# A change to a kernel

A Trainium2 kernel in Tile. Each change is traced through the code before it is run; then its result is given, and at the end why.

## The inputs

From the reference program:

~~~python
D_MODEL = 1024
BATCH = 1
SEQ = 512
DEPTH = 2
D_MIX = D_MODEL
D_S5 = D_MIX // 2
S5_GROUP = 16
S5_GROUPS = D_S5 // S5_GROUP
S5_STATE = 64
DT_MIN = 0.001
DT_MAX = 0.1
D_GLA = D_MIX - D_S5
GLA_HEADS = 4
GLA_DV = D_GLA // GLA_HEADS
GLA_DK = GLA_DV // 2
GLA_KDIM = GLA_HEADS * GLA_DK
GLA_GATE_RANK = 16
GLA_GATE_NORM = 16.0
GLA_CHUNK = 64
D_IN = D_S5 + 2 * GLA_KDIM + 2 * D_GLA + GLA_GATE_RANK
D_FF = 256 * (-(-(8 * D_MODEL) // (3 * 256)))
EPS = 1e-6
kernel_name = "hymba_s5_gla_hybrid_trunk"
_drawn_inputs = setup_inputs
def setup_inputs(seed: int = 0) -> dict:
    key = jax.random.key(seed)
    ks = jax.random.split(key, 22)
    n_idx = jnp.arange(S5_STATE, dtype=jnp.float32)
    lam_im = jnp.broadcast_to(jnp.pi * n_idx, (DEPTH, S5_GROUPS, S5_STATE))
    return {
        'x': _normal(ks[0], (BATCH, SEQ, D_MODEL), 1.0),
        'norm_mix': 1.0 + _normal(ks[1], (DEPTH, D_MODEL), 0.02),
        'w_in': _normal(ks[2], (DEPTH, D_MODEL, D_IN), D_MODEL ** -0.5),
        's5_lam_re': -0.5 + _normal(ks[3], (DEPTH, S5_GROUPS, S5_STATE), 0.01),
        's5_lam_im': lam_im + _normal(ks[4], (DEPTH, S5_GROUPS, S5_STATE), 0.01),
        's5_b_re': _normal(ks[5], (DEPTH, S5_GROUPS, S5_STATE, S5_GROUP), (2 * S5_GROUP) ** -0.5),
        's5_b_im': _normal(ks[6], (DEPTH, S5_GROUPS, S5_STATE, S5_GROUP), (2 * S5_GROUP) ** -0.5),
        's5_c_re': _normal(ks[7], (DEPTH, S5_GROUPS, S5_GROUP, S5_STATE), S5_STATE ** -0.5),
        's5_c_im': _normal(ks[8], (DEPTH, S5_GROUPS, S5_GROUP, S5_STATE), S5_STATE ** -0.5),
        's5_d': _normal(ks[9], (DEPTH, D_S5), 1.0),
        's5_log_step': jax.random.uniform(ks[10], (DEPTH, S5_GROUPS), jnp.float32,
                                          minval=math.log(DT_MIN), maxval=math.log(DT_MAX)),
        's5_w_glu': _normal(ks[11], (DEPTH, D_S5, D_S5), D_S5 ** -0.5),
        's5_b_glu': _normal(ks[12], (DEPTH, D_S5), 0.02),
        's5_out_norm': 1.0 + _normal(ks[13], (DEPTH, D_S5), 0.02),
        'gla_w_gate': _normal(ks[14], (DEPTH, GLA_GATE_RANK, GLA_KDIM), GLA_GATE_RANK ** -0.5),
        'gla_b_gate': _normal(ks[15], (DEPTH, GLA_KDIM), 0.1),
        'gla_out_norm': 1.0 + _normal(ks[16], (DEPTH, D_GLA), 0.02),
        'w_out': _normal(ks[17], (DEPTH, D_MIX, D_MODEL), D_MIX ** -0.5),
        'norm_ffn': 1.0 + _normal(ks[18], (DEPTH, D_MODEL), 0.02),
        'w_ffn_in': _normal(ks[19], (DEPTH, D_MODEL, 2 * D_FF), D_MODEL ** -0.5),
        'w_ffn_out': _normal(ks[20], (DEPTH, D_FF, D_MODEL), D_FF ** -0.5),
        'norm_final': 1.0 + _normal(ks[21], (D_MODEL,), 0.02),
    }
def setup_inputs(seed=0):
    import zlib
    import numpy as np
    out = dict(_drawn_inputs(seed))
    spreads = {}
    factors = {'s5_lam_re': 8.0,
     's5_b_glu': 7.353,
     's5_out_norm': 3.119,
     'gla_out_norm': 5.718,
     'norm_ffn': 3.112,
     'norm_final': 2.749}
    for name, (base, spread) in spreads.items():
        noise = np.random.default_rng([zlib.crc32(name.encode()), seed]).standard_normal(out[name].shape)
        drawn = base * np.exp(spread * noise) if base else spread * noise
        out[name] = __import__('jax').numpy.asarray(drawn.astype(out[name].dtype))
    for name, factor in factors.items():
        out[name] = (out[name] * factor).astype(out[name].dtype)
    return out
~~~

## The kernel

This version passes the check below. Parts that the changes do not touch are left out, as marked.

~~~python
import math
from contextlib import ExitStack
import numpy as np
import concourse.bass as bass
import concourse.tile as tile
from concourse import mybir
from concourse._compat import with_exitstack
F32 = mybir.dt.float32
F32R = mybir.dt.float32r
U32 = mybir.dt.uint32
AF = mybir.ActivationFunctionType
ALU = mybir.AluOpType
P = 128
L = 512
DM = 1024
KD = DM // P
DEPTH = 2
D_IN = 2064
DFF = 2816
NFF = DFF // P
EPS = 1e-6
NCH = 8
TS = 4
CS = 16
NB = 4
UB = 8
WARM = 9
AUXG = (1, 2)
NFULL = KD - 2
HL = L // 2
halfs = (slice(0, HL), slice(HL, L))
FIN_ORDER = (1, 0, 2, 3)
FIN_POOL = ((1, 0),)
FIN_SOLO = ((1, 1),)
FIN_ACT = ((1, 3),)
GLU_MID = 1
NORM_AT = 3
POOL_W = (17,)
FF_PARTS = (3, 4, 5, 5, 5)
O_Q, O_K, O_V, O_G, O_R = 512, 768, 1024, 1536, 2048
SMALL = {}
# ... lines 42 to 48 left out
NSMALL = _off
NHEAD = SMALL["wgate"][0]
NROT = 16 + P // 16
CONST = {}
# ... lines 53 to 56 left out
NCONST = _off
NCST = NCONST - NROT
def ff_plan():
    parts = []
    n0 = 0
    for n in FF_PARTS:
        parts.append(list(range(n0, n0 + n)))
        n0 += n
    return parts
def out_order(kk):
    order = []
    head = [(n, k) for n in range(2) for k in kk[:-1]] + [(n, kk[-1]) for n in range(2)]
    order += head
    for n in range(2, KD):
        order += [(n, k) for k in kk]
    return order
TAIL = [("glu", n) for n in range(4)] + [("s5", n) for n in range(KD)] + [("gla", n) for n in range(KD)]
def block_order():
# ... lines 75 to 84 left out
    for what, n in TAIL:
        if what == "glu":
            order += [("glu", k, n * P) for k in range(4)]
        else:
            order += [("out", 4 * (what == "gla") + k, n * P) for k in range(4)]
    parts = ff_plan()
    def ff_in(j):
        r = []
        for base in (0, DFF):
            r += [("fin", k, base + j * P) for k in range(KD)]
        return r
    for i, part in enumerate(parts):
        order += [b for j in (part if i == 0 else part[1:]) for b in ff_in(j)]
        if i + 1 < len(parts):
            order += ff_in(parts[i + 1][0])
        order += [("fout", k, n * P) for n, k in out_order(part)]
    return order
ORDER = block_order()
BIDX = {b: i for i, b in enumerate(ORDER)}
NUNIT = len(ORDER) // UB
assert NUNIT * UB == len(ORDER) == len(BIDX)
class Weights:
    LOOK = 2
    def __init__(self, tc, pool, src):
        self.tc, self.nc, self.pool, self.src = tc, tc.nc, pool, src
        self.raw, self.split = {}, {}
        self.next_raw = self.next_split = 0
    def load(self, upto):
        while self.next_raw <= min(upto, DEPTH * NUNIT - 1):
            u = self.next_raw
            t = self.pool.tile([P, UB * P], F32, tag="raw", name=f"raw{u}", bufs=2)
            self.raw[u] = t
            self.next_raw += 1
            self.nc.sync.dma_start(t, self.src[u])
    def head(self):
        raw = self.raw.pop(0)
        hi = self.pool.tile([P, UB * P], F32R, tag="whi", name="whi0", bufs=3)
        lo = self.pool.tile([P, UB * P], F32R, tag="wlo", name="wlo0", bufs=3)
        self.split[0] = (hi, lo)
        self.next_split = 1
        for a, b in ((0, 2), (2, 8)):
            s = slice(a * P, b * P)
            self.nc.scalar.copy(hi[:, s], raw[:, s])
            self.nc.vector.tensor_tensor(lo[:, s], raw[:, s], hi[:, s].bitcast(F32), op=ALU.subtract)
            yield
    def ensure(self, u):
        while self.next_split <= min(u + self.LOOK, DEPTH * NUNIT - 1):
            v = self.next_split
            self.load(v + 1)
            raw = self.raw.pop(v)
            hi = self.pool.tile([P, UB * P], F32R, tag="whi", name=f"whi{v}", bufs=3)
            lo = self.pool.tile([P, UB * P], F32R, tag="wlo", name=f"wlo{v}", bufs=3)
            self.nc.scalar.copy(hi, raw)
            with self.tc.high_priority():
                (self.nc.gpsimd if v in POOL_W else self.nc.vector).tensor_tensor(lo, raw, hi.bitcast(F32), op=ALU.subtract)
            self.split[v] = (hi, lo)
            self.next_split += 1
            self.split.pop(v - 6, None)
    def tick(self):
        if self.at % UB == UB - 1:
            self.ensure(self.at // UB + 1)
    def get(self, l, blk, width=1):
        b = BIDX[blk]
        u = l * NUNIT + b // UB
        s = (b % UB) * P
        self.ensure(u)
        self.at = l * NUNIT * UB + b + width - 1
        hi, lo = self.split[u]
        return hi[:, s:s + width * P], lo[:, s:s + width * P]
@with_exitstack
def tile_trunk(
    ctx: ExitStack,
    tc: tile.TileContext,
    xt: bass.AP,
    wst: bass.AP,
    wr: bass.AP,
    small: bass.AP,
    s5l: bass.AP,
    s5bc: bass.AP,
    const: bass.AP,
    out: bass.AP,
):
    nc = tc.nc
    PS = bass.MemoryType.PSUM
    cp = ctx.enter_context(tc.tile_pool(name="cp", bufs=1))
    wp = ctx.enter_context(tc.tile_pool(name="wp", bufs=1))
    ap = ctx.enter_context(tc.tile_pool(name="ap", bufs=1))
    pp = ctx.enter_context(tc.tile_pool(name="pp", bufs=1, space=PS))
    NACT = 47
    def act(name, dt=F32, shape=(P, L)):
        return ap.tile(list(shape), dt, tag="act", name=name, bufs=NACT)
    def psum(name, tag="mm"):
        return pp.tile([P, L], F32, tag=tag, name=name, bufs=4)
    W = Weights(tc, wp, wst)
    xall = cp.tile([P, NHEAD + KD * L], F32, name="xall")
    xT = [xall[:, NHEAD + k * L:NHEAD + (k + 1) * L] for k in range(KD)]
    cst = cp.tile([P, NCST], F32, name="cst")
    sml = [cp.tile([P, NSMALL], F32, name=f"sml{l}") for l in range(DEPTH)]
    lam = cp.tile([P, 3, DEPTH, 16], F32, name="lam")
    cidx_t = cp.tile([P, NROT], F32, name="cidx_t")
    ones = cp.tile([P, P], F32, name="ones")
    bias = cp.tile([P, 4], F32, name="bias")
    b_eps, b_one, b_hpi = bias[:, 0:1], bias[:, 1:2], bias[:, 2:3]
    loaded = [None]
    def table(name):
        if loaded[0] != name:
            nc.scalar.preload_act_table_set(name)
            loaded[0] = name
    GELU = "gelu_apprx_tanh_and_others"
    LNEXP, SILU = "natural_log_exp_and_others", "silu_and_others"
    def startup():
        table(LNEXP)
        raw0 = wp.tile([P, UB * P], F32, tag="raw", name="raw0", bufs=2)
        W.raw[0], W.next_raw = raw0, 1
        def load_x(k0, k1):
            a, b = (NHEAD + k0 * L if k0 else 0), NHEAD + k1 * L
            nc.sync.dma_start(xall[:, a:b], xt[:, a:b])
        def load_w(a, b):
            nc.sync.dma_start(raw0[:, a * P:b * P], wst[0][:, a * P:b * P])
        load_x(0, 1)
        load_w(0, 2)
        load_x(1, 2)
        load_w(2, 8)
        load_x(2, 4)
        W.load(1)
        load_x(4, 6)
        load_x(6, 8)
        nc.sync.dma_start(lam, s5l)
        wr_load(0)
        nc.sync.dma_start(cidx_t, const[:, CONST["cidx"][0]:CONST["cidx"][1]])
        nc.sync.dma_start(sml[0][:, NHEAD:], small[0][:, NHEAD:])
        nc.vector.memset(ones, 1.0)
        warm = psum("warm", "aux")
        for _ in range(WARM):
            nc.tensor.matmul(warm[:, 0:P], ones, ones, start=True, stop=True)
        nc.vector.memset(bias[:, 0:1], EPS)
        nc.vector.memset(bias[:, 1:2], 1.0)
        nc.vector.memset(bias[:, 2:3], math.pi / 2)
    def C(n):
        a, b = CONST[n]
        return cst[:, a:b]
    def S(l, n):
        a, b = SMALL[n]
        if l == 0 and b <= NHEAD:
            return xall[:, a:b]
        return sml[l][:, a:b]
    Wk = cp.tile([P, 16, 2, P], F32, name="Wk")
    Vx = cp.tile([P, 16, 2, TS, 2, 16], F32, name="Vx")
    Tz = cp.tile([P, 16, P], F32, name="Tz")
    cosT = cp.tile([P, 16, P], F32, name="cosT")
    sinT = cp.tile([P, 16, P], F32, name="sinT")
    M, A, SB = ALU.mult, ALU.add, ALU.subtract
    RND = 1.5 * 2.0 ** 23
    NS = DEPTH * 16
    sp = {}
    def prep_small():
        v = nc.vector
        def st(n):
            sp[n] = cp.tile([P, NS], F32, name=f"sp_{n}")
            return sp[n]
        tmp = act("sptmp")
        cnt = [0]
        def tm():
            i = cnt[0] % 16
            cnt[0] += 1
            return tmp[:, NS * i:NS * i + NS]
        def tt(o, a, b, op):
            v.tensor_tensor(o, a, b, op=op)
        lr, li, ls = (lam[:, i].rearrange("p a b -> p (a b)") for i in range(3))
        step, dl, th, mag = tm(), tm(), tm(), tm()
        mag4 = st("mag4")
        nc.scalar.activation(step, ls, AF.Exp)
        tt(dl, lr, step, M)
        tt(th, li, step, M)
        nc.scalar.activation(mag, dl, AF.Exp)
        nc.scalar.activation(mag4, dl, AF.Exp, scale=float(TS))
        kk, r0, ab, sn, cs = tm(), tm(), tm(), tm(), tm()
        v.tensor_scalar(kk, th, 1.0 / (2 * math.pi), RND, op0=M, op1=A)
        v.tensor_scalar(kk, kk, -RND, None, op0=A)
        c1 = 6.28125
        c2 = float(np.float32(np.round((2 * math.pi - c1) * 2.0 ** 22) / 2.0 ** 22))
        c3 = 2 * math.pi - c1 - c2
        v.scalar_tensor_tensor(r0, kk, -c1, th, op0=M, op1=A)
        v.scalar_tensor_tensor(r0, kk, -c2, r0, op0=M, op1=A)
        v.scalar_tensor_tensor(r0, kk, -c3, r0, op0=M, op1=A)
        PIF = 3.1415925
        v.tensor_scalar(r0, r0, PIF, -PIF, op0=ALU.min, op1=ALU.max)
        rho, rk, rhi, rlo = tm(), tm(), st("rhi"), st("rlo")
        v.tensor_scalar(rho, r0, TS / (2 * math.pi), None, op0=M)
        v.tensor_scalar(rk, rho, RND, -RND, op0=A, op1=A)
        tt(rho, rho, rk, SB)
        v.tensor_scalar(rhi, rho, 192.0, -192.0, op0=A, op1=A)
# ... lines 277 to 301 left out
        def cmul(n, x, y):
            r, i = st(f"a{n}r"), st(f"a{n}i")
            xr, xi, yr, yi = sp[f"a{x}r"], sp[f"a{x}i"], sp[f"a{y}r"], sp[f"a{y}i"]
            tt(r, xr, yr, M)
            tt(t1, xi, yi, M)
            tt(r, r, t1, SB)
            tt(i, xr, yi, M)
            tt(t1, xi, yr, M)
            tt(i, i, t1, A)
# ... lines 311 to 314 left out
    def bcast(a, shape, axis):
        return a.unsqueeze(axis).to_broadcast(list(shape))
    def spv(n, l):
        return sp[n][:, 16 * l:16 * l + 16]
    g3 = [P, 16, 16]
    def v3(t, i=0):
        return t[:, 256 * i:256 * i + 256].rearrange("p (a b) -> p a b", a=16)
    def v4(t):
        return t.rearrange("p (a b) -> p a b", a=4)
    def prep_load(l, blks=None):
        bcs = []
        for i in range(2):
            t = act(f"bc{l}{i}")
            nc.sync.dma_start(t, s5bc[l][:, 2 * i:2 * i + 2].rearrange("p a b -> p (a b)"))
            bcs.append(t)
        return bcs, *(blks or blocks(l))
    def blocks(l):
        return zeros(f"bk{l}"), zeros(f"ck{l}")
    def zeros(name):
        r = []
        for i in range(2):
            t = act(f"{name}{i}")
            nc.gpsimd.memset(t, 0.0)
            r.append(t)
        return r
    def blk4(t):
        return t.rearrange("p (a b c) -> p a b c", a=16, b=2)
    def cplx(e, l, xr, xi, yr, yi, dst_r, dst_i, conj=False):
        ta, tb = act(f"pt{l}"), act(f"pt{l}")
        u = [v3(ta, 0), v3(ta, 1), v3(tb, 0), v3(tb, 1)]
# ... lines 345 to 348 left out
        for o, a, b in dst_r(u[0], u[1]):
            e.tensor_tensor(o, a, b, op=A if conj else SB)
        for o, a, b in dst_i(u[2], u[3]):
            if conj:
                e.tensor_tensor(o, b, a, op=SB)
            else:
                e.tensor_tensor(o, a, b, op=A)
    def halves(t):
        def f(a, b):
            return [
                (t[64 * g:64 * g + 64, :, g, :], a[64 * g:64 * g + 64], b[64 * g:64 * g + 64])
                for g in range(2)
            ]
        return f
    def prep_w(l, e, pl):
# ... lines 364 to 373 left out
        def to_w(t, part, d):
            for q in range(4):
                nc.vector.transpose(
                    Wk[32 * d:32 * d + 32, :, part, 32 * q:32 * q + 32], t[32 * q:32 * q + 32]
                )
        def flat(t):
            return t.rearrange("p a b -> p (a b)")
# ... lines 381 to 385 left out
        for n in (2, 3, 1):
            w = ws[n]
            for t in w:
                nc.gpsimd.memset(t, 0.0)
            if n > 1:
                cplx(nc.gpsimd, l, bbr, bbi, spv(f"a{n}r", l), spv(f"a{n}i", l),
                     halves(blk4(w[0])), halves(blk4(w[1])))
        to_w(bk[0], 0, 3)
# ... lines 394 to 402 left out
    def prep_v(l, e, pl):
# ... lines 404 to 410 left out
        for n in (1, 2, 3, 4):
            cplx(e, l, cr, nci, spv(f"a{n}r", l), spv(f"a{n}i", l),
                 halves(Vx[:, :, 0, n - 1]), halves(Vx[:, :, 1, n - 1]), conj=True)
            yield
        idd = act(f"idd{l}")
# ... lines 416 to 423 left out
        ps = psum(f"kt{l}", "aux")
        for j in range(4):
            c = slice(j * P, j * P + 32), slice(j * P + 32, (j + 1) * P)
            for part in range(2):
                for b in range(NB):
                    pr = 4 * b + j
                    q = slice(32 * pr, 32 * pr + 32)
                    nc.tensor.matmul(
                        ps[32 * b:32 * b + 32, c[0]], bk[part][:, q], ck[part][:, q],
                        start=(part == 0), stop=(part == 1),
                    )
            for part in range(2):
                for b in range(NB):
                    pr = 4 * b + j
                    nc.tensor.matmul(
                        ps[32 * b:32 * b + 32, c[1]], bk[part][:, 32 * pr:32 * pr + 32],
                        Vx[:, pr, part, 0:3].rearrange("p a b c -> p (a b c)"),
# ... lines 441 to 457 left out
        def v16(t):
            return t[:, 0:16 * NROT].rearrange("p (a b) -> p a b", a=16)
        cidx = bcast(cidx_t, sh, 1)
        f, k, g = act(f"rf{l}"), act(f"rk{l}"), act(f"rg{l}")
        v = nc.vector
        n = 16 * NROT
        v.tensor_tensor(v16(f), cidx, bcast(sp["rhi"][:, sl], sh, 2), op=M)
        v.tensor_scalar(k[:, 0:n], f[:, 0:n], RND, -RND, op0=A, op1=A)
        v.tensor_tensor(f[:, 0:n], f[:, 0:n], k[:, 0:n], op=SB)
        v.tensor_tensor(v16(g), cidx, bcast(sp["rlo"][:, sl], sh, 2), op=M)
        v.tensor_tensor(f[:, 0:n], f[:, 0:n], g[:, 0:n], op=A)
        v.tensor_scalar(k[:, 0:n], f[:, 0:n], RND, -RND, op0=A, op1=A)
        v.tensor_tensor(f[:, 0:n], f[:, 0:n], k[:, 0:n], op=SB)
        yield
        table(SILU)
        nc.scalar.activation(k[:, 0:n], f[:, 0:n], AF.Abs)
        nc.scalar.activation(g[:, 0:n], f[:, 0:n], AF.Sin, scale=6.283185)
        nc.scalar.activation(k[:, 0:n], k[:, 0:n], AF.Sin, scale=-6.283185, bias=b_hpi)
        yield
        for b in range(NB):
            so = slice(4 * b, 4 * b + 4)
            full = [P, 4, P // 16, 16]
            def fine(t):
                return v16(t)[:, so, 0:16].unsqueeze(2).to_broadcast(full)
            def coarse(t):
                return v16(t)[:, so, 16:NROT].unsqueeze(3).to_broadcast(full)
            def tv(t):
                return t.rearrange("p a (x y) -> p a x y", y=16)
            t = act(f"rt{l}{b}")
            tw = t.rearrange("p (a x y) -> p a x y", a=4, y=16)
            co, si = tv(cosT[:, so]), tv(sinT[:, so])
            e.tensor_tensor(co, coarse(k), fine(k), op=M)
            e.tensor_tensor(tw, coarse(g), fine(g), op=M)
            e.tensor_tensor(co, co, tw, op=SB)
            e.tensor_tensor(si, coarse(g), fine(k), op=M)
            e.tensor_tensor(tw, coarse(k), fine(g), op=M)
            e.tensor_tensor(si, si, tw, op=A)
            yield
    def mm3(ps, whi, wlo, xh, xl, start, stop):
        nc.tensor.matmul(ps, whi, xh, start=start, stop=False)
        nc.tensor.matmul(ps, whi, xl, start=False, stop=False)
        nc.tensor.matmul(ps, wlo, xh, start=False, stop=stop)
    def split(name, src, gain=None, eng=nc.vector):
        hi, lo = act(name + "h", F32R), act(name + "l", F32R)
        if gain is None:
            nc.scalar.copy(hi, src)
            eng.tensor_tensor(lo, src, hi.bitcast(F32), op=ALU.subtract)
        else:
            nc.scalar.activation(hi, src, AF.Copy, scale=gain)
            nc.vector.scalar_tensor_tensor(
                lo, src, gain, hi.bitcast(F32), op0=ALU.mult, op1=ALU.subtract
            )
        return hi, lo
    class SumSq:
        def __init__(self, name):
            self.acc, self.name, self.eng = None, name, nc.gpsimd
        def add(self, src, scale=1.0):
            t = act(f"sq_{self.name}")
            nc.scalar.activation(t, src, AF.Square, scale=scale)
            if self.acc is None:
                self.acc = t
            else:
                self.eng.tensor_tensor(self.acc, self.acc, t, op=ALU.add)
    def rstd_of(sq, n, name, sq2=None):
        ps = psum(f"ss_{name}", "aux")
        nc.tensor.matmul(ps, ones, sq, start=True, stop=sq2 is None)
        if sq2 is not None:
            nc.tensor.matmul(ps, ones, sq2, start=False, stop=True)
        r = act(f"rs_{name}")
        table(LNEXP)
        nc.scalar.activation(r, ps, AF.Ln, scale=1.0 / n, bias=b_eps)
        nc.scalar.activation(r, r, AF.Exp, scale=-0.5)
        return r
    class XPrep:
        def __init__(self, l, which):
            self.h, self.l, self.gain = {}, {}, S(l, which)
            self.ss = SumSq(f"x{l}{which}")
        def split(self, k):
            self.h[k], self.l[k] = split(f"x{k}", xT[k], self.gain[:, k:k + 1])
        def add(self, k):
            self.split(k)
            self.ss.add(xT[k])
    wrs, wraw = {}, {}
    def wr_load(l):
        wraw[l] = act(f"wrr{l}", F32, (P, KD, 16))
        nc.sync.dma_start(wraw[l], wr[l])
    def r_weights(l):
        raw = wraw.pop(l)
        t = wrs[l] = cp.tile([P, KD, 32], F32, tag="wrs", name=f"wrs{l}")
        nc.gpsimd.memset(t[:, :, 16:32], 0.0)
        nc.vector.tensor_tensor(t[:, :, 0:16], raw, bcast(S(l, "nmix"), [P, KD, 16], 2), op=M)
    def ntc(t):
        return t.rearrange("p (n t c) -> p n t c", n=NCH, t=TS)
    def nct(t):
        return t.rearrange("p (n c t) -> p n t c", n=NCH, t=TS)
    def mix(l, xp, nxt, bg):
        def dense(blkf, name, tag="mm", at=None):
            ps = psum(name, tag)
            for k in range(KD):
                hi, lo = W.get(l, blkf(k))
                mm3(ps, hi, lo, xp.h[k], xp.l[k], k == 0, k == KD - 1)
                if at and k in at:
                    at[k]()
            W.tick()
            flush()
            return ps
        late = []
        region = ExitStack()
        def flush():
            while late:
                late.pop(0)()
        wr_s = wrs[l]
        R = {}
        def norm():
            rstd = R["rstd"] = rstd_of(xp.ss.acc, DM, f"mix{l}")
            pt = psum(f"rc{l}", "aux")
            for m in range(4):
                nc.tensor.matmul(
                    pt[:, m:m + 1], xp.ss.acc[:, m * P:(m + 1) * P], ones[:, 0:1],
                    start=True, stop=True,
                )
            rcol = R["rcol"] = cp.tile([P, 4], F32, tag="rcol", name=f"rcol{l}")
            table(LNEXP)
            nc.scalar.activation(rcol, pt[:, 0:4], AF.Ln, scale=1.0 / DM, bias=b_eps)
            nc.scalar.activation(rcol, rcol, AF.Exp, scale=-1.0)
        def unit_rows():
            rU = R["rU"] = act(f"rU{l}", F32, (P, P))
            rv = ntc(R["rstd"])
            for t in range(TS):
                h = slice(32 * t, 32 * t + 32)
                nc.vector.tensor_copy(rU[h].rearrange("p (n c) -> p n c", n=NCH), rv[h, :, t, :])
        U = {}
        def pair(b0, b1, name):
            ps = [psum(f"{name}{i}") for i in range(2)]
            for i, k in [(i, k) for k in range(KD) for i in range(2)]:
                hi, lo = W.get(l, (b0, b1)[i](k))
                mm3(ps[i], hi, lo, xp.h[k], xp.l[k], k == 0, k == KD - 1)
            return ps
        def u_pair():
            ps = pair(lambda k: ("in", k, 0), lambda k: ("in", k, P), f"u{l}")
            r_tile()
            def stats():
                norm()
                with tc.high_priority():
                    nc.vector.tensor_tensor(R["r"], R["psr"], R["rstd"], op=M)
                unit_rows()
                if l == 0:
                    bg()
                u_evac(0, ps[0])
                W.LOOK = 2
            if l == 0:
                W.LOOK = 1
            ps2 = dense(lambda k: ("in", k, 2 * P), f"u{l}2", at={NORM_AT: stats})
            gate_a(0)
            gate_a(1)
            u_copy(1, ps[1])
            gate_c(0)
            gate_c(1)
            u_scale(1)
            u_evac(2, ps2)
        def u_tile(b, mid=None):
            ps = dense(lambda k: ("in", k, b * P), f"u{l}{b}")
            if mid is not None:
                mid()
            u_copy(b, ps)
            if l == 0:
                bg()
            u_scale(b)
        def u_evac(b, ps):
            u_copy(b, ps)
            u_scale(b)
        def u_scale(b):
            nc.vector.tensor_tensor(U[b], U[b], bcast(R["rU"], [P, 4, P], 1), op=M)
        def u_copy(b, ps):
            u = act(f"U{l}{b}", F32, (P, 4, P))
            pv = ntc(ps)
            for j in range(4):
                for t in range(TS):
                    nc.scalar.copy(
                        u[32 * t:32 * t + 32, j].rearrange("p (n c) -> p n c", n=NCH),
                        pv[32 * j:32 * j + 32, :, t, :],
                    )
            U[b] = u
        def r_tile():
            psr = R["psr"] = psum(f"r{l}")
            for k0 in (0, 4):
                for j in range(4):
                    k = k0 + j
                    nc.tensor.matmul(
                        psr[32 * j:32 * j + 32], wr_s[:, k], xT[k], start=(k0 == 0), stop=(k0 == 4),
                    )
            R["r"] = act(f"rsb{l}")
        E, dec, qd, ki, ke = {}, {}, {}, {}, {}
        cums = {}
        def gate_a(hp):
            ps = psum(f"gt{l}{hp}", "aux")
            a = SMALL["wgate"][0] + hp * P
            nc.tensor.matmul(ps, sml[l][:, a:a + P], R["r"], start=True, stop=True)
            bg_ = S(l, "bgate")[:, hp:hp + 1]
            ab, mn = act(f"ab{l}{hp}"), act(f"mn{l}{hp}")
# ... lines 658 to 664 left out
        def gate_c(hp):
            ab, mn = cums[hp]
            cum = ab
            with tc.high_priority():
                nc.vector.tensor_tensor(mn, mn, ab, op=SB)
                nc.vector.tensor_tensor_scan(cum, C("reset"), mn, 0.0, M, A)
                cv = cum.rearrange("p (n s) -> p n s", n=NCH)
                nc.vector.tensor_tensor(
                    mn.rearrange("p (n s) -> p n s", n=NCH), cv[:, :, 63:64].to_broadcast([P, NCH, 64]), cv,
                    op=SB,
                )
        def gate_b(hp):
            cum, mn = cums.pop(hp)
            e, ei, ee = act(f"E{l}{hp}"), act(f"Ei{l}{hp}"), act(f"Ee{l}{hp}")
            table(LNEXP)
            nc.scalar.activation(ntc(e), nct(cum), AF.Exp, scale=1.0 / 16)
            nc.scalar.activation(ntc(ei), nct(cum), AF.Exp, scale=-1.0 / 16)
            nc.scalar.activation(ntc(ee), nct(mn), AF.Exp, scale=1.0 / 16)
            d = dec[hp] = cp.tile([P, NCH], F32, tag=f"dec{hp}", name=f"dec{l}{hp}")
            nc.vector.tensor_copy(d, e.rearrange("p (n s) -> p n s", n=NCH)[:, :, 63])
            E[hp] = (e, ei, ee)
        def q_tile(hp, mid=None):
            ps = dense(lambda k: ("in", k, O_Q + hp * P), f"q{l}{hp}")
            if mid is not None:
                mid()
            e = E[hp][0]
            nc.vector.scalar_tensor_tensor(e, ps, 0.125, e, op0=M, op1=M)
            qz = [act(f"qz{l}{hp}{i}", F32, (P, 4, 2, 64)) for i in range(2)]
            for i in range(2):
                hf = slice(i * L // 2, (i + 1) * L // 2)
                for d in range(2):
                    r = slice(64 * d, 64 * d + 64)
                    nc.gpsimd.memset(qz[i][r, :, 1 - d], 0.0)
                    nc.vector.tensor_tensor(
                        qz[i][r, :, d], e[r, hf].rearrange("p (n t) -> p n t", n=4),
# ... lines 700 to 702 left out
        def k_tile(hp):
            ps = dense(lambda k: ("in", k, O_K + hp * P), f"k{l}{hp}")
            _, ei, ee = E[hp]
            nc.vector.tensor_tensor(ei, ps, ei, op=M)
            nc.vector.tensor_tensor(ee, ps, ee, op=M)
            ki[hp], ke[hp] = ei, ee
        rot = {}
        def s5_fwd(b):
            ps = [psum(f"x{l}{b}{i}", "aux") for i in range(2)]
            for part in range(2):
                for j in range(4):
                    nc.tensor.matmul(
                        ps[part][:, j * P:(j + 1) * P], Wk[:, 4 * b + j, part], U[b][:, j],
                        start=True, stop=True,
                    )
            co = cosT[:, 4 * b:4 * b + 4].rearrange("p a b -> p (a b)")
# ... lines 719 to 724 left out
            v.tensor_tensor(a3, ps[1], co, op=M)
            pe = nc.gpsimd
            pe.tensor_tensor(a1, a1, a2, op=A)
            pe.tensor_tensor(a3, a3, a4, op=SB)
# ... lines 729 to 737 left out
        def s5_back(b):
# ... lines 739 to 741 left out
            sr, sm = act(f"sr{l}{b}"), act(f"sm{l}{b}")
            nc.gpsimd.memset(v4(sr)[:, :, 0:1], 0.0)
            nc.gpsimd.memset(v4(sm)[:, :, 0:1], 0.0)
            v.tensor_tensor(a1, a2, co, op=M)
            v.tensor_tensor(a3, a4, si, op=M)
            pe = nc.gpsimd
            pe.tensor_tensor(
                v4(sr)[:, :, 1:P], v4(a1)[:, :, 0:P - 1], v4(a3)[:, :, 0:P - 1], op=SB
# ... lines 750 to 755 left out
            sst5[b] = (sr, sm)
        y, yh = {}, {}
        def s5_y(b):
            sr, sm = sst5.pop(b)
            ps = psum(f"y{l}{b}", "aux")
            for j in range(4):
                o = ps[:, j * P:(j + 1) * P]
                pr = 4 * b + j
                cs = slice(j * P, (j + 1) * P)
                nc.tensor.matmul(o, Tz[:, pr], U[b][:, j], start=True, stop=False)
                for part, s_ in ((0, sr), (1, sm)):
                    nc.tensor.matmul(
                        o, Vx[:, pr, part].rearrange("p a b c -> p (a b c)"), s_[:, cs],
                        start=False, stop=(part == 1),
                    )
            t_ = y[b] = act(f"y{l}{b}")
# ... lines 772 to 781 left out
        def v_tiles(mid):
            flush()
            vps = [psum(f"v{l}{m}") for m in range(4)]
            for k in range(KD):
                hi, lo = W.get(l, ("in", k, O_V), 4)
                for m in range(4):
                    ms = slice(m * P, (m + 1) * P)
                    nc.tensor.matmul(vps[m], xp.h[k][:, ms], hi, start=(k == 0), stop=False)
                    nc.tensor.matmul(vps[m], xp.h[k][:, ms], lo, start=False, stop=False)
                    nc.tensor.matmul(vps[m], xp.l[k][:, ms], hi, start=False, stop=(k == KD - 1))
                if k < KD - 1:
                    W.tick()
                for f in mid.get(k, ()):
                    f()
            for m in range(4):
                t = act(f"v{l}{m}")
                if m % 2:
                    nc.vector.tensor_scalar(t, vps[m], R["rcol"][:, m:m + 1], None, op0=M)
                else:
                    nc.scalar.mul(t, vps[m], R["rcol"][:, m:m + 1])
                v_sb.append(t)
            W.tick()
        keT, Sst, upds = [], [], {}
        def ke_t(hp):
            ps = psum(f"kT{l}{hp}", "aux")
            for m in range(4):
                ms = slice(m * P, (m + 1) * P)
                nc.tensor.transpose(ps[:, ms], ke[hp][:, ms], C("ident"))
            t = act(f"keT{l}{hp}")
            nc.scalar.copy(t, ps)
            keT.append(t)
        def upd_a(hp):
            sst = [act(f"sst{l}{hp}{i}", F32, (P, 4, P)) for i in range(2)]
            Sst.append(sst)
            ups = [psum(f"up{l}{hp}{par}") for par in range(2)]
            for n in range(NCH - 1):
                tk = slice(64 * (n % 2), 64 * (n % 2) + 64)
                for e in range(2):
                    nc.tensor.matmul(
                        ups[n % 2][64 * e:64 * e + 64, (n // 2) * P:(n // 2 + 1) * P],
                        keT[hp][tk, (n // 2) * P + 64 * e:(n // 2) * P + 64 * e + 64],
                        v_sb[n // 2][tk, (2 * hp + e) * P:(2 * hp + e + 1) * P],
                        start=True, stop=True,
                    )
            upds[hp] = ups
        def upd_b(hp):
            ups, sst = upds.pop(hp), Sst[hp]
            for n in range(NCH - 1):
                up = ups[n % 2][:, (n // 2) * P:(n // 2 + 1) * P]
                nxt_s = sst[(n + 1) // 4][:, (n + 1) % 4]
                if n == 0:
                    nc.vector.tensor_copy(nxt_s, up)
                else:
                    nc.vector.scalar_tensor_tensor(
                        nxt_s, sst[n // 4][:, n % 4], dec[hp][:, n:n + 1], up, op0=M, op1=A,
                    )
        scT = {}
        def score(h):
            hp, dk = h // 2, slice(64 * (h % 2), 64 * (h % 2) + 64)
            t = act(f"sc{l}{h}")
            nc.gpsimd.memset(t, 0.0)
            ps = psum(f"sc{l}{h}", "aux")
            for m in range(4):
                ms = slice(m * P, (m + 1) * P)
                q = qd[hp][m // 2][dk, 2 * (m % 2):2 * (m % 2) + 2, h % 2]
                nc.tensor.matmul(ps[:, ms], ki[hp][dk, ms], q, start=True, stop=True)
            nc.vector.copy_predicated(v4(t), bcast(C("causal"), [P, 4, P], 1).bitcast(U32), v4(ps))
            scT[h] = t
        sg = {}
        def g_tile(h):
            ps = dense(lambda k: ("in", k, O_G + h * P), f"g{l}{h}", "aux" if h in AUXG else "mm")
            g = act(f"g{l}{h}")
            nc.vector.tensor_tensor(g, ps, R["rstd"], op=M)
            sg[h] = g
            if l == 0 and h < 3:
                table(SILU)
                nc.scalar.activation(g, g, AF.Silu)
                return
            t = act(f"th{l}{h}")
            if loaded[0] != SILU:
                table(GELU)
            nc.scalar.activation(t, g, AF.Tanh, scale=0.5)
            late.append(lambda: nc.vector.scalar_tensor_tensor(g, t, 1.0, g, op0=A, op1=M))
        o_sb = {}
        def o_half(hp, i):
            pm = psum(f"o{l}{hp}{i}", "aux")
            ps = pm.rearrange("p (n e t) -> p n e t", n=4, e=2)
            for j in range(2):
                m = 2 * i + j
                for e in range(2):
                    h = 2 * hp + e
                    nc.tensor.matmul(
                        ps[:, 2 * j:2 * j + 2, e], v_sb[m][:, h * P:(h + 1) * P],
                        scT[h][:, m * P:(m + 1) * P], start=j == 0 and e == 0, stop=False,
                    )
                for n in (2 * m, 2 * m + 1):
                    if n == 0:
                        continue
                    nc.tensor.matmul(
                        pm[:, (n % 4) * P:(n % 4 + 1) * P], Sst[hp][n // 4][:, n % 4],
                        qd[hp][i][:, n % 4].rearrange("p e t -> p (e t)"),
                        start=False, stop=n % 4 == 3,
                    )
            for e in range(2):
                h = 2 * hp + e
                if i == 0:
                    o_sb[h] = (act(f"o{l}{h}"), act(f"os{l}{h}"))
                o, sq = (t[:, 256 * i:256 * i + 256].rearrange("p (n t) -> p n t", n=4) for t in o_sb[h])
                nc.scalar.copy(o, ps[:, :, e])
                nc.scalar.activation(sq, ps[:, :, e], AF.Square)
        hbias = cp.tile([P, 4], F32, tag="hb", name=f"hb{l}")
        hg = cp.tile([P, 8], F32, tag="hg", name=f"hg{l}")
        nc.vector.tensor_scalar(hbias, S(l, "bglu"), 0.5, None, op0=M)
        nc.vector.tensor_scalar(hg[:, 0:4], S(l, "s5n"), 0.5, None, op0=M)
        nsilu = 3 if l == 0 else 0
        if nsilu:
            nc.vector.tensor_copy(hg[:, 4:4 + nsilu], S(l, "glan")[:, 0:nsilu])
        nc.vector.tensor_scalar(hg[:, 4 + nsilu:8], S(l, "glan")[:, nsilu:], 0.5, None, op0=M)
        ss = SumSq(f"s5{l}")
        go, s5o = {}, {}
        def glu(n, *mid):
            ps = psum(f"gl{l}{n}")
            for k in range(4):
                hi, lo = W.get(l, ("glu", k, n * P))
                mm3(ps, hi, lo, yh[k][0], yh[k][1], k == 0, k == 3)
                if k == GLU_MID:
                    for f in mid:
                        f()
            t = act(f"gt{l}{n}")
            table(GELU)
            nc.scalar.activation(t, ps, AF.Tanh, scale=0.5, bias=hbias[:, n:n + 1])
            nc.vector.scalar_tensor_tensor(t, t, 1.0, y[n], op0=A, op1=M)
            s5o[n] = split(f"so{l}{n}", t, hg[:, n:n + 1])
            ss.add(t, 0.5)
        def gla_out(h):
            r = rstd_of(o_sb[h][1], P, f"gla{l}{h}")
            o = o_sb[h][0]
            nc.vector.tensor_tensor(o, o, r, op=M)
            nc.vector.scalar_tensor_tensor(o, o, hg[:, 4 + h:5 + h], sg[h], op0=M, op1=M)
            go[h] = split(f"go{l}{h}", o)
        def s5_norm():
            R["s5"] = rstd_of(ss.acc, 512, f"s5{l}")
        held = []
        def w_gla(n):
            ps = psum(f"wo{l}g{n}")
            for k in range(4):
                hi, lo = W.get(l, ("out", 4 + k, n * P))
                mm3(ps, hi, lo, go[k][0], go[k][1], k == 0, k == 3)
            nc.vector.tensor_tensor(xT[n], xT[n], ps, op=A)
            nxt.add(n)
        def s5_evac(n, ps):
            t = act(f"wo{l}{n}")
            nc.vector.tensor_tensor(t, ps, R["s5"], op=M)
            nc.gpsimd.tensor_tensor(xT[n], xT[n], t, op=A)
        def w_s5(n):
            ps = psum(f"wo{l}s{n}")
            for k in range(4):
                hi, lo = W.get(l, ("out", k, n * P))
                mm3(ps, hi, lo, s5o[k][0], s5o[k][1], k == 0, k == 3)
            held.append((n, ps))
            if n == 1:
                s5_norm()
            if n >= 1:
                while held:
                    s5_evac(*held.pop(0))
        def y_split(b):
            yh[b] = split(f"yg{l}{b}", y[b], eng=nc.gpsimd if l == 0 and b < 3 else nc.vector)
        if l > 0:
            u_pair()
            u_tile(3, lambda: (gate_b(0), gate_b(1)))
            s5_fwd(0)
            q_tile(0)
            s5_back(0)
            s5_fwd(1)
            k_tile(0)
            q_tile(1)
            s5_y(0)
            s5_back(1)
            s5_fwd(2)
            k_tile(1)
            s5_y(1)
            s5_back(2)
            s5_fwd(3)
            g_tile(0)
            ke_t(0)
            ke_t(1)
            s5_back(3)
            g_tile(1)
            s5_y(2)
            g_tile(2)
            y_split(0)
            y_split(1)
            y_split(2)
            v_tiles({k: [lambda h=k // 2 - 1: score(h)] for k in (2, 4, 6)})
            score(3)
            s5_y(3)
            y_split(3)
            g_tile(3)
        else:
            region.enter_context(tc.manual_schedule(engines={mybir.EngineType.DVE}))
            u_pair()
            bg()
            bg()
            u_tile(3, lambda: (gate_b(0), gate_b(1)))
            q_tile(0)
            bg()
            k_tile(0)
            bg()
            q_tile(1)
            bg()
            k_tile(1)
            bg()
            g_tile(0)
            bg()
            g_tile(1)
            ke_t(0)
            bg()
            g_tile(2)
            ke_t(1)
            bg()
            region.close()
            v_tiles({
                0: [bg, bg],
                1: [bg],
                2: [lambda: s5_fwd(0), bg],
                3: [lambda: s5_back(0)],
                4: [lambda: score(0), lambda: s5_fwd(1)],
# ... lines 1009 to 1030 left out
        after = {
            ("glu", 1): lambda: upd_b(1),
            ("glu", 3): lambda: o_half(1, 1),
        }
        after.update({("s5", n): lambda n=n: gla_out(n) for n in range(4)})
        for key in TAIL:
            what, n = key
            if what == "glu":
                glu(n, *([hooks[key]] if key in hooks else []))
            else:
                (w_gla if what == "gla" else w_s5)(n)
            if key in after:
                after[key]()
    def ffn(l, xp, nxt, bg):
# ... lines 1045 to 1047 left out
        def ff_in(j):
            pg, pu = psum(f"fg{l}{j}"), psum(f"fu{l}{j}")
            first = rstd[0] is None
            ks = [range(KD - 1), (KD - 1,)] if first else [range(KD)]
            for kk in ks:
                for base, ps in ((0, pg), (DFF, pu)):
# ... lines 1054 to 1056 left out
            if first:
                rstd[0] = rstd_of(xp.ss.acc, DM, f"ffn{l}")
            g, u = act(f"fg{l}{j}"), act(f"fu{l}{j}")
            nc.vector.tensor_tensor(g, pg, rstd[0], op=M)
# ... lines 1061 to 1063 left out
            nc.vector.tensor_tensor(u, g, u, op=M)
            hs[j] = split(f"h{l}{j}", u)
            bg()
        def ff_out(part, last):
            ps = {}
            if last and l + 1 == DEPTH:
                table(LNEXP)
            for n, k in out_order(part):
                if last and l + 1 == DEPTH and n >= NFULL:
                    continue
                if n not in ps:
                    ps[n] = psum(f"fo{l}{n}")
                hi, lo = W.get(l, ("fout", k, n * P))
                mm3(ps[n], hi, lo, hs[k][0], hs[k][1], k == part[0], k == part[-1])
                if k == part[-1]:
                    nc.vector.tensor_tensor(xT[n], xT[n], ps[n], op=A)
                    if last:
                        nxt.add(n)
            if last and l + 1 == DEPTH:
                with tc.manual_schedule(engines={mybir.EngineType.DVE}):
                    ff_end(part)
        def ff_end(part):
            blk = {(n, k): W.get(l, ("fout", k, n * P)) for n in range(NFULL, KD) for k in part}
            def tile_half(n, h, at=None, *pre):
                ps = psum(f"fo{l}{n}{h}")
                c = halfs[h]
                for k in part:
                    if k == at:
                        for f in pre:
                            f()
                    hi, lo = blk[n, k]
                    mm3(ps[:, 0:HL], hi, lo, hs[k][0][:, c], hs[k][1][:, c], k == part[0], k == part[-1])
                nc.vector.tensor_tensor(xT[n][:, c], xT[n][:, c], ps[:, 0:HL], op=A)
                nxt.add_half(n, h)
# ... lines 1098 to 1107 left out
        for i, part in enumerate(parts):
            for j in (part if i == 0 else part[1:]):
                ff_in(j)
            if i + 1 < len(parts):
                ff_in(parts[i + 1][0])
            ff_out(part, i + 1 == len(parts))
    class Final:
        def __init__(self):
            self.ss = SumSq("fin")
            self.gain = S(0, "nfin")
            self.sq, self.r, self.ps = {}, {}, {}
        def add(self, k):
            self.ss.add(xT[k])
            nc.scalar.mul(xT[k], xT[k], self.gain[:, k:k + 1])
        def add_half(self, k, h):
            t = self.sq[k, h] = act(f"sqh{k}{h}")[:, 0:HL]
            nc.scalar.activation(t, xT[k][:, halfs[h]], AF.Square)
            if k < KD - 1:
                nc.gpsimd.tensor_tensor(t, t, self.ss.acc[:, halfs[h]], op=A)
        def stat(self, h, k):
            first, last = k == NFULL, k == KD - 1
            if first:
                self.ps[h] = psum(f"ss_fin{h}", "aux")[:, 0:HL]
            nc.tensor.matmul(self.ps[h], ones, self.sq[k, h], start=first, stop=last)
            if last:
                r = self.r[h] = act(f"rs_fin{h}")[:, 0:HL]
                nc.scalar.activation(r, self.ps[h], AF.Ln, scale=1.0 / DM, bias=b_eps)
                nc.scalar.activation(r, r, AF.Exp, scale=-0.5)
        def scale(self, h, order):
            for i in order:
                o = act(f"fin{h}{i}", F32, (P, 2, HL))
                for k in (2 * i, 2 * i + 1):
                    x, y = xT[k][:, halfs[h]], o[:, k % 2]
                    if k >= NFULL:
                        nc.vector.scalar_tensor_tensor(y, x, self.gain[:, k:k + 1], self.r[h], op0=M, op1=M)
                    else:
                        (nc.gpsimd if (h, i) in FIN_POOL else nc.vector).tensor_tensor(y, x, self.r[h], op=M)
                    if (h, i) in FIN_SOLO:
                        nc.sync.dma_start(out[h][:, k], y)
                if (h, i) in FIN_SOLO:
                    continue
                (nc.scalar if (h, i) in FIN_ACT else nc.sync).dma_start(out[h][:, 2 * i:2 * i + 2], o)
    def chain(*gens):
        for g in gens:
            yield from g
    def drain(g):
        for _ in g:
            pass
    with tc.manual_schedule(engines={mybir.EngineType.PE, mybir.EngineType.Activation, mybir.EngineType.SP}):
        startup()
        xp = XPrep(0, "nmix")
        small_ = prep_small()
        rots = prep_rot(0, nc.gpsimd)
        nc.gpsimd.memset(Vx, 0.0)
        nc.gpsimd.memset(Tz, 0.0)
        blks = blocks(0)
        head = W.head()
        next(head)
        for k in range(KD):
            xp.split(k)
            if k == 1:
                next(head)
# ... lines 1170 to 1185 left out
        pw_ = prep_w(0, nc.vector, pl)
        pv_ = prep_v(0, nc.gpsimd, pl)
        next(pv_)
        step0 = [0]
        BG_W = (1, 0, 1, 1, 1, 1, 1, 1, 1, 1, 1)
        def bg0():
# ... lines 1192 to 1198 left out
            i -= 1
            for _ in range(BG_W[i] if i < len(BG_W) else 0):
                next(pw_, None)
            if i == 4:
# ... lines 1203 to 1209 left out
        for l in range(DEPTH):
            xf = XPrep(l, "nffn")
            mix(l, xp, xf, bg0)
            if l + 1 < DEPTH:
                xp = XPrep(l + 1, "nmix")
                side = {}
                def bg1():
                    if not side:
                        wr_load(l + 1)
                        side["pl"], side["n"] = prep_load(l + 1), 0
                        return
                    if "g" not in side:
                        r_weights(l + 1)
                        side["g"] = chain(
                            prep_w(l + 1, nc.gpsimd, side["pl"]),
                            prep_v(l + 1, nc.gpsimd, side["pl"]),
                            prep_rot(l + 1, nc.gpsimd),
                        )
                    side["n"] += 1
                    for _ in range(1 if side["n"] < 8 else 2):
                        next(side["g"], None)
                with tc.manual_schedule(engines={mybir.EngineType.DVE}):
                    ffn(l, xf, xp, bg1)
                drain(side["g"])
            else:
                fin = Final()
                ffn(l, xf, fin, lambda: None)
def tokens():
    n, t, c = np.meshgrid(np.arange(NCH), np.arange(TS), np.arange(CS), indexing="ij")
    return (64 * n + TS * c + t).ravel()
def lay_out(a):
# ... lines 1241 to 1252 left out
    def put(l, n, v):
        a0, b0 = SMALL[n]
        small[l, :v.shape[0], a0:b0] = v
    def gp(v):
        return v.reshape(16, 2, 64).transpose(1, 2, 0).reshape(P, 16)
    s5l = np.empty((P, 3, DEPTH, 16), np.float32)
    s5bc = np.empty((DEPTH, P, 4, 16, 16), np.float32)
    for l in range(DEPTH):
# ... lines 1261 to 1267 left out
        put(l, "dskip", np.tile(f["s5_d"][l].reshape(16, 32).T, (TS, 1)))
# ... lines 1269 to 1278 left out
    def putc(n, v):
        const[:, CONST[n][0]:CONST[n][1]] = v
# ... lines 1281 to 1287 left out
_INS = ["xt", "wst", "wr", "small", "s5l", "s5bc", "const"]
def kernel(**inputs):
    import concourse.bacc as bacc
    from concourse.bass_utils import run_bass_kernel_spmd
    arr = lay_out(inputs)
    nc = bacc.Bacc("TRN2", target_bir_lowering=False, num_devices=1)
    arrays, args = {}, []
    for name in _INS:
        arrays[f"in_{name}_dram"] = arr[name]
        args.append(nc.dram_tensor(f"in_{name}_dram", arr[name].shape, F32, kind="ExternalInput").ap())
    args.append(nc.dram_tensor("out_0_dram", (2, P, KD, HL), F32, kind="ExternalOutput").ap())
    with tile.TileContext(nc, schedule_with_timeline_sim=True) as tc:
        tile_trunk(tc, *args)
    r = run_bass_kernel_spmd(nc, [arrays], core_ids=[0])
# ... lines 1302 to 1306 left out
~~~

## The check

Each version is built for the chip and then run in the instruction-level simulator with its race detector on. The run must end, and the outputs must be finite and agree with the reference within bounds. A version can fail by a data race, a semaphore race, a deadlock, NaN or inf, wrong values, a read of memory that it has not written, or a refusal by the build. The simulator fills memory that was never written with NaN and refuses most reads of bytes that still belong to an earlier tile. Tile gives a tile its slot at its first write; tiles of one tag take their slots in the order in which the code first writes them, while other ready work may be reordered; a deadlock over slots is found when the kernel is built. The race detector takes semaphore waits and drains, with what follows from them, as order. Queue order serves between TensorE's matmuls and transposes, except in the row-tile case below; on another engine it does not order a compute instruction's write after an earlier compute instruction's read, whatever the distance. It also counts as data races, when nothing orders them, two engines on one PSUM bank and 32-partition quadrant, reads included; two matmuls from different row tiles of one tiling mode into one bank and quadrant; and two Pool instructions in which different Q7 cores both read or both write the same 16 partitions, the cores being counted from each operand's start partition. A wait on an engine's compute instruction covers its earlier compute instructions. Most reads of SBUF or PSUM bytes last written under another tensor's name are refused, padding included.

## Change 1, to the kernel above

~~~diff
--- before.py
+++ after.py
@@ -182,7 +182,8 @@
     sml = [cp.tile([P, NSMALL], F32, name=f"sml{l}") for l in range(DEPTH)]
     lam = cp.tile([P, 3, DEPTH, 16], F32, name="lam")
     cidx_t = cp.tile([P, NROT], F32, name="cidx_t")
-    ones = cp.tile([P, P], F32, name="ones")
+    ones_r = cp.tile([P, P], F32R, name="ones")
+    ones = ones_r.bitcast(F32)
     bias = cp.tile([P, 4], F32, name="bias")
     b_eps, b_one, b_hpi = bias[:, 0:1], bias[:, 1:2], bias[:, 2:3]
     loaded = [None]
@@ -213,7 +214,7 @@
         wr_load(0)
         nc.sync.dma_start(cidx_t, const[:, CONST["cidx"][0]:CONST["cidx"][1]])
         nc.sync.dma_start(sml[0][:, NHEAD:], small[0][:, NHEAD:])
-        nc.vector.memset(ones, 1.0)
+        nc.vector.memset(ones_r, 1.0)
         warm = psum("warm", "aux")
         for _ in range(WARM):
             nc.tensor.matmul(warm[:, 0:P], ones, ones, start=True, stop=True)
@@ -518,11 +519,13 @@
                 self.acc = t
             else:
                 self.eng.tensor_tensor(self.acc, self.acc, t, op=ALU.add)
-    def rstd_of(sq, n, name, sq2=None):
+    def rstd_of(sq, n, name):
         ps = psum(f"ss_{name}", "aux")
-        nc.tensor.matmul(ps, ones, sq, start=True, stop=sq2 is None)
-        if sq2 is not None:
-            nc.tensor.matmul(ps, ones, sq2, start=False, stop=True)
+        if isinstance(sq, tuple):
+            nc.tensor.matmul(ps, ones_r, sq[0], start=True, stop=False)
+            nc.tensor.matmul(ps, ones_r, sq[1], start=False, stop=True)
+        else:
+            nc.tensor.matmul(ps, ones, sq, start=True, stop=True)
         r = act(f"rs_{name}")
         table(LNEXP)
         nc.scalar.activation(r, ps, AF.Ln, scale=1.0 / n, bias=b_eps)
@@ -862,7 +865,7 @@
                 table(GELU)
             nc.scalar.activation(t, g, AF.Tanh, scale=0.5)
             late.append(lambda: nc.vector.scalar_tensor_tensor(g, t, 1.0, g, op0=A, op1=M))
-        o_sb = {}
+        o_sb, oss = {}, {}
         def o_half(hp, i):
             pm = psum(f"o{l}{hp}{i}", "aux")
             ps = pm.rearrange("p (n e t) -> p n e t", n=4, e=2)
@@ -889,6 +892,9 @@
                 o, sq = (t[:, 256 * i:256 * i + 256].rearrange("p (n t) -> p n t", n=4) for t in o_sb[h])
                 nc.scalar.copy(o, ps[:, :, e])
                 nc.scalar.activation(sq, ps[:, :, e], AF.Square)
+            if i:
+                for h in (2 * hp, 2 * hp + 1):
+                    oss[h] = split(f"oq{l}{h}", o_sb[h][1], eng=nc.gpsimd)
         hbias = cp.tile([P, 4], F32, tag="hb", name=f"hb{l}")
         hg = cp.tile([P, 8], F32, tag="hg", name=f"hg{l}")
         nc.vector.tensor_scalar(hbias, S(l, "bglu"), 0.5, None, op0=M)
@@ -914,7 +920,7 @@
             s5o[n] = split(f"so{l}{n}", t, hg[:, n:n + 1])
             ss.add(t, 0.5)
         def gla_out(h):
-            r = rstd_of(o_sb[h][1], P, f"gla{l}{h}")
+            r = rstd_of(oss[h], P, f"gla{l}{h}")
             o = o_sb[h][0]
             nc.vector.tensor_tensor(o, o, r, op=M)
             nc.vector.scalar_tensor_tensor(o, o, hg[:, 4 + h:5 + h], sg[h], op0=M, op1=M)
@@ -945,7 +951,7 @@
                 while held:
                     s5_evac(*held.pop(0))
         def y_split(b):
-            yh[b] = split(f"yg{l}{b}", y[b], eng=nc.gpsimd if l == 0 and b < 3 else nc.vector)
+            yh[b] = split(f"yg{l}{b}", y[b])
         if l > 0:
             u_pair()
             u_tile(3, lambda: (gate_b(0), gate_b(1)))
~~~

### Trace

1. The hunks, in order.
- H1: `ones` becomes a `[P, P]` F32R tile `ones_r` in pool `cp` (name "ones", 512 B per partition as before). `ones` is now its F32 bitcast view.
- H2: the VectorE `memset` in `startup` writes 1.0 through `ones_r`, so its output dtype is F32R.
- H3: `rstd_of` loses `sq2`. A tuple `sq` gives two F32R matmuls into one "aux" PSUM bank `ss_{name}`. A plain `sq` keeps the single F32 matmul.
- H4: new dict `oss`.
- H5: at the end of `o_half(hp, 1)`, two `split` calls on `o_sb[h][1]`: four new "act" tiles (hi, lo per head, F32R, `[128, 512]`), a ScalarE copy and a GpSimd subtract each.
- H6: `gla_out(h)` passes `oss[h]` in place of `o_sb[h][1]`.
- H7: `y_split` always uses VectorE for the subtract. Before, GpSimd did it for layer 0, b < 3.

2. H1 and H2: who writes the bytes before the first read? `nc.vector.memset(ones_r, 1.0)` covers all 128 × 128 elements and precedes `matmul(warm[:, 0:P], ones, ones, ...)`. The view and the tile are one tensor named "ones", so the other-name refusal does not apply. Tile draws the read-after-write wait from the tile's history.

3. H2: is a VectorE memset with an F32R output legal? The printed F32R writers are `nc.scalar.copy(hi, ...)`, `activation(hi, ..., AF.Copy)`, `tensor_tensor(lo, ...)` and `scalar_tensor_tensor(lo, ...)`. None is a memset. The Trainium skill does not say which dtypes MEMSET accepts. The element is 4 bytes, alignment is unchanged, and 1.0 has no low mantissa bits to lose. The instruction form is new to this kernel, so the question stays open as a possible refusal by the build.

4. H1: F32 reads of the F32R tile. `warm`, the plain branch of `rstd_of`, `ones[:, 0:1]` in `norm` and `Final.stat` read the F32 view as matmul operands, paired with F32 tiles (`xp.ss.acc`, `ss.acc`, `self.sq`). Both operands are F32 in each case, and the bits read are those of 1.0. Values in these paths equal the earlier ones if step 3 holds.

5. H3: callers. The printed calls are `rstd_of(xp.ss.acc, DM, ...)` twice, `rstd_of(ss.acc, 512, ...)` and `gla_out`. None passes a fourth argument. `Final.stat` issues its own matmuls. Lines of `ff_end` and `ffn` are left out and are not guessed at.

6. H3: the tuple branch. `matmul(ps, ones_r, sq[0], start=True, stop=False)` then `matmul(ps, ones_r, sq[1], start=False, stop=True)`. Stationary `[128, 128]` F32R, moving `[128, 512]` F32R, output 512 fp32 columns, which is one 2 KiB bank. The Trainium skill, PSUM — Partial Sum Buffer, states that the first-flag matmul clears the written bits over the bank on the quadrants it writes and that matmuls complete in program order. Here M = 128 covers all four quadrants, the first matmul sets all 512 columns, and the second adds. Its warning on two groups open in one bank is met: `ps` is a tile of its own, read only afterwards by `activation(r, ps, AF.Ln, ...)`. The count of "aux" tiles is unchanged, one per call.

7. H3, values. hi = sq rounded to F32R, lo = sq − hi. The sum over partitions of hi + lo restores the sum of squares up to the rounding of lo, a second-order error. `ones_r` is exact, so the third term of `mm3` (`wlo × xh`) would be zero and is rightly absent. Could `Ln` see a negative argument? hi ≥ 0 and |lo| is a small fraction of hi, so the total stays non-negative, and `bias=b_eps` adds 1e-6. No NaN arises.

8. H5: is `o_sb[h][1]` fully written when split? `o_half(hp, 0)` allocates the pair and writes columns 0:256 by `activation(sq, ps[:, :, e], AF.Square)`. `o_half(hp, 1)` writes 256:512, using the `o_sb[h]` that only i = 0 creates. The split follows the `e` loop at i = 1, so heads 0, 1 (hp = 0) and 2, 3 (hp = 1) have all 512 columns written. The hi and lo tiles are each written whole before the matmuls read them.

9. H5, engines. On ScalarE the copy comes after the Square of the same tile, and Tile adds the wait. The ScalarE queue gains one copy per head with no PSUM operand. On GpSimd, `tensor_tensor(lo, src, hi.bitcast(F32))` has three SBUF operands, so the rule against PSUM on that engine holds. All operands start at partition 0 and span 128, so each Q7 core keeps its own 16 partitions, as do the neighbours `self.eng.tensor_tensor(self.acc, ...)` and the add in `s5_evac`. Between these instructions the cross-core race of the check has no operand to arise from.

10. H6: is `oss[h]` set in time? `("glu", 3)` runs `o_half(1, 1)`, before `("s5", n)` runs `gla_out(n)` for n = 0..3. The call of `o_half(0, 1)` is not printed (lines 1009 to 1030). `gla_out(0)` already needed both halves of `o_sb[0][1]` at the same point, so that call lies before it.

11. H5, slots of tag "act", `NACT = 47`, 2 KiB each, no SBUF growth. Per head, `os` (one tile, live until `gla_out(h)`) is replaced by hi and lo, and `os` frees after the subtract: +1 steady, +2 during a split. Live tiles at the split in `o_half(1, 1)`: `y[n]` was last read by `glu(n)` and `yh` by `glu(3)`, and `v_sb`, `scT`, `qd`, `Sst` by the matmuls of `o_half`, so these free without later code. Remaining: `s5o` 8, `ss.acc` 1, `sg` 4, `o` 4, `oss[0..1]` 4, `os[2..3]` 2, new 4, total 27.

12. The earlier split, `o_half(0, 1)`, at the worst printed estimate before `glu(0)`: `y` 4, `yh` 8, `sg` 4, `v_sb` 4, `scT[2..3]` 2, `qd[1]` 2, `Sst[1]` 2, `dec` in `cp`, `keT[1]` 1, `o_sb` up to 8, new 4: 39. At `glu(1)` add `s5o` 4, `ss` 2, `t` 1 less one freed `y` and two freed `os`: about 43. That is under 47, but PE and ScalarE run in a fixed manual order and the hook positions are left out, so a slot deadlock is possible, not shown.

13. H7. VectorE is legal for the subtract, the form that `y_split` used for b = 3 and layer 1. Both inputs start at partition 0, so the different-quadrant hang does not apply. No wait is removed; Tile regenerates the edges from `hi` to `lo` to the `glu` matmuls for the new engine.

14. Weighing. Races, unwritten reads, PSUM flags and values close on printed lines (steps 2, 6, 7, 8, 9). Two points stay open: the F32R memset (step 3) and the slot count (step 12). Tracing begins with `startup`, so `nc.vector.memset(ones_r, 1.0)` is met first, and it is the one instruction form with no support in the code. If accepted, a pass is the likely result. The forecast is a refusal by the build at that memset, held with modest confidence, a pass second and a slot deadlock third.

Verdict before the run: the build refuses it (chance of passing: 42 in 100).

### Result

The version was refused by the build.

~~~text
AssertionError: memset: ap has dtype dt.float32r, which MEMSET cannot write (the compiler back end fails NEFF generation with NCC_IXCG864, an ISA check); memset a float32 bitcast of the access pattern instead, ap.bitcast(dt.float32), which fills it with the constant's float32 bits (a float32r matmul truncates the low 12 mantissa bits of whatever the tile holds)
  line 1306, in kernel: tile_trunk(tc, *args)
  line 1163, in tile_trunk: startup()
  line 217, in startup: nc.vector.memset(ones_r, 1.0)
~~~

## Trying a fix

Step 3 left this open: line 217, `nc.vector.memset(ones_r, 1.0)`, is the refused instruction, because MEMSET cannot write `dt.float32r`. The repair can fill the same bytes through a float32 view, which `ones` already is, and keep `ones_r` for the matmuls.

~~~diff
--- before.py
+++ after.py
@@ -215,5 +215,5 @@
         nc.sync.dma_start(cidx_t, const[:, CONST["cidx"][0]:CONST["cidx"][1]])
         nc.sync.dma_start(sml[0][:, NHEAD:], small[0][:, NHEAD:])
-        nc.vector.memset(ones_r, 1.0)
+        nc.vector.memset(ones, 1.0)
         warm = psum("warm", "aux")
         for _ in range(WARM):
~~~

`ones` views every byte of `ones_r`, so the memset is a plain float32 one and 1.0 has nothing in the truncated low 12 mantissa bits. No other printed memset writes a float32r tile. The refusal came in `startup`, before the new splits were traced, so a slot deadlock in "act", put at about 43 of 47 tiles by step 12, or a data race there may still show. A pass is more likely. Chance of passing: 76 in 100.

The patched version passed the check.

The run confirms that the float32 view builds and that the outputs stay within bounds; neither a slot deadlock nor a data race showed. The patched version was not run on a chip. The patch cures the fault, adds no order and gives up no part of the change: `ones_r` still feeds both matmuls of the tuple branch. The new splits and the move in `y_split` passed only together, and no other printed memset needs mending.

## Why change 1 failed

The deciding rule comes from the message: MEMSET cannot write an access pattern of dtype float32r, whatever the constant, and the builder asserts this while tracing. The dtype is that of the access pattern, not that of the bytes, so the same tile may be filled through its float32 view. Before the change, `ones` was a plain F32 tile, which kept this memset legal.

On a chip. The build refuses this version, so no program exists and nothing reaches a chip.

The trace in hindsight. Step 3 decided it: it left the legality of the memset open, and the message closes it as a refusal.

Step 12's "about 43" adds up: 39 + 4 + 2 + 1 − 1 − 2 is 43, but it is an estimate on guessed hook positions; steps 10 and 12 rest on left-out lines.

The patched version differs only in the memset operand, so the slot deadlock feared in steps 12 and 14 does not occur with `NACT = 47`. The pass agrees with what steps 4 to 9 and 13 concluded, without testing any of them alone.

To carry over. When a tile's dtype changes to F32R, list each instruction that writes it and check the output dtype of each: the builder refuses a `memset` through a float32r access pattern, while a memset through its `bitcast(F32)` view builds.
